# A change to a kernel

A Trainium2 kernel in raw Bass. Each change is traced through the code before it is run; then its result is given, and at the end why.

## The inputs

From the reference program:

~~~python
D_MODEL = 1024
BATCH = 1
SEQ = 512
DEPTH = 2
CHUNK = 64
Q_BLOCK = 128
MEM_LEN = 256
MLA_HEADS = 8
QK_NOPE_DIM = 64
QK_ROPE_DIM = 32
V_HEAD_DIM = 64
Q_LORA_RANK = 256
KV_LORA_RANK = 256
MLA_WIDTH = MLA_HEADS * V_HEAD_DIM
CONV_WIDTH = D_MODEL - MLA_WIDTH
CONV_TAPS = 31
IN_COLS = Q_LORA_RANK + KV_LORA_RANK + QK_ROPE_DIM + 2 * CONV_WIDTH
XA_HEADS = 4
XA_HEAD_DIM = D_MODEL // XA_HEADS
FFN_HIDDEN = ((8 * D_MODEL + 3 * 256 - 1) // (3 * 256)) * 256
ALPHA = (2.0 * DEPTH) ** 0.25
BETA = (8.0 * DEPTH) ** -0.25
ROPE_BASE = 10000.0
LN_EPS = 1e-5
RMS_EPS = 1e-6
DEPTH_2 = 1
HEAD_DIM = 64
ATTN_PAIRS = ((128, 1), (512, 4), (2048, 16))
ATTN_GROUPS = 3
ATTN_HEADS_PER_GROUP = 8
ATTN_BLOCK = 64
ROPE_THETA = 10000.0
RET_HEADS = 8
RET_QK_DIM = 64
RET_V_DIM = 128
RET_CHUNK = 128
MOE_GROUPS = 8
MOE_EXPERTS_PER_GROUP = 8
MOE_N_EXPERTS = MOE_GROUPS * MOE_EXPERTS_PER_GROUP
MOE_TOP_K = 2
MOE_HIDDEN = 512
MOE_BLOCK = 128
NORM_EPS = 1e-6
def setup_inputs(seed=0):
    out = dict(first_inputs(seed))
    for name, value in second_inputs(seed + 1).items():
        if name != "x":
            out[name + "_2"] = value
    return out
def setup_inputs(seed=0):
    import zlib
    import numpy as np
    out = dict(_drawn_inputs(seed))
    spreads = {}
    factors = {'mix_b_in': 4.368,
     'mla_q_norm': 8.0,
     'mla_kv_norm': 8.0,
     'conv_dw_b': 3.391,
     'conv_norm_g': 4.239,
     'conv_norm_b': 5.552,
     'norm_mix_w_2': 2.918,
     'b_branch_gate_2': 8.0,
     'ret_gn_w_2': 5.31,
     'norm_moe_w_2': 2.952,
     'moe_b_group_2': 6.906,
     'moe_b_expert_2': 7.187,
     'norm_final_w_2': 2.786}
    for name, (base, spread) in spreads.items():
        noise = np.random.default_rng([zlib.crc32(name.encode()), seed]).standard_normal(out[name].shape)
        drawn = base * np.exp(spread * noise) if base else spread * noise
        out[name] = jnp.asarray(drawn.astype(out[name].dtype))
    for name, factor in factors.items():
        out[name] = (out[name] * factor).astype(out[name].dtype)
    return out
~~~

## The kernel

This version passes the check below. Parts that the changes do not touch are left out, as marked.

~~~python
from contextlib import ExitStack, nullcontext
import numpy as np
import concourse.bass as bass
from concourse import mybir
F32 = mybir.dt.float32
F32R = mybir.dt.float32r
I32 = mybir.dt.int32
BF16 = mybir.dt.bfloat16
F16 = mybir.dt.float16
ALU = mybir.AluOpType
ACT = mybir.ActivationFunctionType
AX = mybir.AxisListType
P = 128
S = 512
NT = S // P
D = 1024
KD = D // P
# ... lines 18 to 21 left out
HEADS, NOPE, ROPE, VDIM = 8, 64, 32, 64
# ... lines 23 to 26 left out
TAPS = 31
# ... lines 28 to 37 left out
DIL = 4
WINDOWS = ((128, 1), (512, 4), (2048, 16))
RH, RQK, RV = 8, 64, 128
GROUPS, PER_GROUP = 8, 8
EXPERTS = GROUPS * PER_GROUP
# ... lines 43 to 49 left out
FAR = 1024.0
VCOLS = NG * P
PC_LAYER = 1 + 2 * CT + 4 + CT * TAPS + 3 * CT
PC_KR, PC_UA, PC_UG, PC_QN, PC_W = 0, 1, 1 + CT, 1 + 2 * CT, 5 + 2 * CT
# ... lines 54 to 65 left out
    def then_inc(self, semaphore, by):
        return self
class Lane:
# ... lines 69 to 73 left out
    def wait_ge(self, semaphore, value):
        if value and self.seen.get(semaphore, 0) < value:
            self.seen[semaphore] = value
            if self.engine is not None:
                self.engine.wait_ge(self.net.handles[semaphore], value)
    def tick(self, *mark):
        semaphore = f"{self.stage}_{self.name}_done"
        self.count += 1
        self.latest = (semaphore, self.count)
        self.net.note(mark, self.latest)
        return self.net.handles.get(semaphore), 1
    def lands(self, semaphore, *mark):
        self.net.landed[semaphore] = self.net.landed.get(semaphore, 0) + 16
        self.net.note(mark, (semaphore, self.net.landed[semaphore]))
        return self.net.handles.get(semaphore), 16
# ... lines 89 to 92 left out
    def matmul(self, *a, **k):
        return self.engine.matmul(*a, **k) if self.engine is not None else Nothing()
    def transpose(self, *a, **k):
        return self.engine.transpose(*a, **k) if self.engine is not None else Nothing()
    def activation(self, *a, **k):
        return self.engine.activation(*a, **k) if self.engine is not None else Nothing()
# ... lines 99 to 102 left out
    def tensor_tensor(self, *a, **k):
        return self.engine.tensor_tensor(*a, **k) if self.engine is not None else Nothing()
    def scalar_tensor_tensor(self, *a, **k):
        return self.engine.scalar_tensor_tensor(*a, **k) if self.engine is not None else Nothing()
    def tensor_tensor_reduce(self, *a, **k):
        return self.engine.tensor_tensor_reduce(*a, **k) if self.engine is not None else Nothing()
    def tensor_tensor_scan(self, *a, **k):
        return self.engine.tensor_tensor_scan(*a, **k) if self.engine is not None else Nothing()
# ... lines 111 to 120 left out
    def dma_start(self, *a, **k):
        return self.engine.dma_start(*a, **k) if self.engine is not None else Nothing()
# ... lines 123 to 128 left out
class Banks:
    def __init__(self, net):
        self.net, self.free = net, [(n, None) for n in range(8)]
    def take(self, e, *product):
        n, mark = self.free.pop(0)
# ... lines 134 to 139 left out
class Net:
# ... lines 141 to 153 left out
    def at(self, *mark):
        return self.marks.get(mark, (None, 0)) if self.counting else self.marks[mark]
    def bank(self, *product):
        return self.psum[self.bank_of[product]] if product in self.bank_of or not self.counting else self.psum[0]
    def semaphores(self):
        for stage in STAGES:
            for lane in LANES:
                if any(v[0] == f"{stage}_{lane}_done" for v in self.marks.values()):
                    self.semaphore(f"{stage}_{lane}_done")
        for name in self.landed:
            self.semaphore(name)
    def semaphore(self, name):
# ... lines 166 to 169 left out
        at = (self.nc.sbuf_base + 31) // 32 * 32
# ... lines 171 to 174 left out
    def rounded(self, x):
        return bass.AP(self.twins[x.tensor.name], x.offset, x.ap)
    def carve_from(self, offset):
        self.taken = offset
    def carve(self, name, *free, parts=P, dt=F32, twin=False):
        n = int(np.prod(free))
        words = -(-(n if dt in (F32, I32) else (n + 1) // 2) // 8) * 8
        at = self.work_at + 4 * self.taken
        self.taken += words
        assert self.taken <= WORK, self.taken / 256
        t = self.nc.alloc_sbuf_tensor_at(name, [parts, n], dt, offset=at)
        if twin:
            self.twins[t.name] = self.nc.alloc_sbuf_tensor_at(f"{name}_rounded", [parts, n], F32R, offset=at)
        v = t[:, :]
        if len(free) == 2:
            v = v.rearrange("p (a b) -> p a b", a=free[0])
        if len(free) == 3:
            v = v.rearrange("p (a b c) -> p a b c", a=free[0], b=free[1])
        if len(free) == 4:
            v = v.rearrange("p (a b c d) -> p a b c d", a=free[0], b=free[1], c=free[2])
        return v
    def memory(self):
# ... lines 197 to 218 left out
        self.xT = self.sb_twin("xT", [P, KD, S])
# ... lines 220 to 223 left out
        carve, carve_from = self.carve, self.carve_from
# ... lines 225 to 298 left out
        self.ks = [carve(f"ks{j}", NG, S) for j in range(2)]
# ... lines 300 to 341 left out
        self.mT = carve("mT", KD, S, twin=True)
        carve_from(merge_tail)
        self.mT_low = carve("mT_low", KD, S, twin=True)
        self.merge_gates = [carve(f"merge_gates{j}", S) for j in range(4)]
        assert self.taken <= XT_LOW_AT
        W = GROUPS + EXPERTS
        carve_from(ret_at)
        self.hn_low, self.hn_high = carve("hn_low", NT, D, twin=True), carve("hn_high", NT, D, twin=True)
# ... lines 350 to 356 stand in the diff
        self.down8, self.iota64 = carve("down8", 8), carve("iota64", EXPERTS)
        self.logits = carve("logits", NT, W)
# ... lines 359 to 362 left out
        self.extra, self.ends = (carve(n, EXPERTS) for n in ("extra", "ends"))
        self.first_local = carve("first_local", NT, 2)
# ... lines 365 to 371 left out
        self.chosen = [carve(f"chosen{j}", NT, 2, CAP, twin=True) for j in range(2)]
# ... lines 373 to 380 left out
        self.rank, self.wide = (carve(n, NT, EXPERTS) for n in ("rank", "wide"))
# ... lines 382 to 388 stand in the diff
        self.xeT = [carve(f"xeT{j}", KD, 2, CAP) for j in range(2)]
# ... lines 390 to 449 left out
        for half in range(2):
# ... lines 451 to 453 left out
        for half in range(2):
# ... lines 455 to 461 left out
        for half in range(2):
# ... lines 463 to 495 left out
    def load_piece(self, e, n):
        name, slot, marks = self.slots[n]
        w = self.plan[n][1]
        for mark in marks:
            e.wait_ge(*self.at(*mark))
        if n == self.up_pieces[EXPERTS - 1]["moe_w3_2"][0]:
            rows = KD // 2
            to = self.expert_piece(n)
            e.dma_start(to[:, 0:rows, :], w[:, 0:rows, :]).then_inc(*e.lands("last_w3_half_landed", "last_half"))
            e.dma_start(to[:, rows:, :], w[:, rows:, :]).then_inc(*e.lands(f"piece_{name}_landed", "landed", n))
            return
        e.dma_start(self.piece_flat(n).rearrange("p (t n) -> p t n", t=w.shape[1]), w).then_inc(*e.lands(f"piece_{name}_landed", "landed", n))
    def load_first_reused(self, e, n):
        halves = []
        for piece in (n, n + 1):
            name, _, marks = self.slots[piece]
            to, w, rows = self.expert_piece(piece), self.plan[piece][1], self.piece_rows(piece) // 2
            halves.append((piece, f"piece_{name}_landed", marks, to, w, rows))
        e.wait_ge(*self.at("half_used", 0))
        for piece, landed, _, to, w, rows in halves:
            e.dma_start(to[:, 0:rows, :], w[:, 0:rows, :]).then_inc(*e.lands(landed, "half_landed", piece))
        for piece, landed, marks, to, w, rows in halves:
# ... lines 518 to 521 left out
        before = -1 if n == self.early else self.split_rank[n] - 3
# ... lines 523 to 564 left out
    def product(self, e, out, lhs, rhs, kt, first=True, last=True):
# ... lines 566 to 576 left out
    def transposes(self, e, bank, blocks, width=P, lo=0):
# ... lines 578 to 583 left out
        at = slice(half * S // 2, (half + 1) * S // 2)
        return lambda k: (self.xT[:, k, at], self.xT_low[:, k, at])
    def two_by_halves_pe(self, e, n, banks, key, marks):
        for half in range(2):
# ... lines 588 to 618 left out
    def rows_to_T_act(self, e, key, i, dst, parts=(0, 4)):
        for b in parts:
            src = self.bank(key, i, b)[:, :].rearrange("p (j c) -> p j c", j=4)
            e.wait_ge(*self.at(key, "turned", i, b))
            self.high_of(e, dst[:, b:b + 4, i * P:(i + 1) * P], src).then_inc(*e.tick(key, "high", i, b))
    def rows_to_T_dve(self, e, key, i, dst, low, parts=(0, 4)):
        for b in parts:
            src = self.bank(key, i, b)[:, :].rearrange("p (j c) -> p j c", j=4)
# ... lines 627 to 664 left out
    def out_tile_pe(self, e, key, kt, lhs, lhs_ready, half, k0, n, i):
        rows = self.piece_rows(n)
        last = k0 + rows == kt
        bank = self.psum[self.bank_of[key, half, i]] if k0 else self.banks.take(e, key, half, i)
# ... lines 669 to 671 left out
        self.product(e, bank[:, :], lambda k: lhs(k0 + k, i), self.piece_cols(n, 0, BANK), rows,
                     first=(k0 == 0), last=last).then_inc(*e.tick(key, "sum", half, i, k0))
# ... lines 674 to 678 left out
        for half in range(2):
# ... lines 680 to 709 left out
    def project_out_dve(self, e, key, label, kt, scale, normed, x_from, after=None, begun=0, late=0):
        pieces = 2 * len(range(0, kt, SLOT // BANK))
        first = max(pieces // 2, 3 if normed else 0)
# ... lines 713 to 755 left out
        for name, dst, src in (("pos", self.pos_i, a["positions"][0].partition_broadcast(P)),
                               ("freq", self.freq, a["c_freq"]), ("cols", self.cols[:, :], a["cols"]),
                               ("swap_q", self.swap_q[:, :], a["c_swap_q"]), ("mask_q", self.mask_q, a["c_mask_q"])):
# ... lines 759 to 818 left out
        bank = self.banks.take(e, "q_turn", layer, g)
# ... lines 820 to 827 left out
        bank = self.banks.take(e, "q_swap", layer, g)
# ... lines 829 to 833 left out
        bank = self.banks.take(e, "q", layer, h // 2)
# ... lines 835 to 837 left out
        bank = self.banks.take(e, "k", layer, h // 2)
# ... lines 839 to 852 left out
    def head_act(self, e, layer, h):
        rows = slice(h % 2 * NOPE, (h % 2 + 1) * NOPE)
# ... lines 855 to 865 left out
    def head_dve(self, e, layer, h):
        rows = slice(h % 4 * ROPE, (h % 4 + 1) * ROPE)
# ... lines 868 to 883 left out
        l, banks, at = layer, self.banks, self.at
# ... lines 885 to 929 left out
        bank = banks.take(e, "kr_swap", l)
# ... lines 931 to 1005 left out
        bank = self.banks.take(e, "zT", layer, i)
# ... lines 1007 to 1028 left out
    def half_values_pe(self, e, layer, u):
# ... lines 1030 to 1039 left out
        self.product(e, self.bank("mem_v", layer, q, m)[:, 0:2 * P],
                     lambda k: self.memT[:, k0 + k, m * P:(m + 1) * P], lambda k: cols(k0 + k), KD // 2,
                     first=(k0 == 0), last=(k0 > 0)).then_inc(*e.tick("pe", "mem_v", layer, q, m, k0))
# ... lines 1043 to 1068 left out
        l, at = layer, self.at
# ... lines 1070 to 1155 left out
        l, at = layer, self.at
# ... lines 1157 to 1238 left out
        bank = self.bank("zT", layer, i)
# ... lines 1240 to 1279 left out
        l, banks, at = layer, self.banks, self.at
# ... lines 1281 to 1359 left out
        l, at, a = layer, self.at, self.a
# ... lines 1361 to 1404 left out
        l, at = layer, self.at
# ... lines 1406 to 1497 left out
        for half in range(2):
# ... lines 1499 to 1552 left out
        l, at, a = layer, self.at, self.a
# ... lines 1554 to 1587 left out
        l, at = layer, self.at
# ... lines 1589 to 1631 left out
        for mark in ready:
# ... lines 1633 to 1657 left out
        bank = self.bank("a_qk", pair, n)
# ... lines 1659 to 1675 left out
        half, part, label = n // 4, n % 2, "retention gate"
# ... lines 1677 to 1689 left out
    def item_pe(self, e, pair, item):
# ... lines 1691 to 1710 left out
        bank, x = self.banks.take(e, "a_v", pair, n), self.x_tile(n)
        for part, piece in enumerate(self.held):
            rows = self.piece_rows(piece)
            e.wait_ge(*self.piece_ready(piece))
            ins = self.product(e, bank[:, 0:VCOLS], lambda k: x(part * rows + k), self.piece_cols(piece, 0, VCOLS), rows,
                               first=(part == 0), last=(part == 1))
# ... lines 1717 to 1724 left out
        half, label = n // 4, "retention gate"
# ... lines 1726 to 1785 left out
    def attention_pe(self, e):
# ... lines 1787 to 1790 left out
        for n in range(len(steps) + 1):
            first, second, others = self.items_beside(n)
# ... lines 1793 to 1826 left out
        bank = self.banks.take(e, "apT", n, 2)
# ... lines 1828 to 1832 left out
        bank = self.banks.take(e, "ay", pair) if r == 0 else self.bank("ay", pair)
# ... lines 1834 to 1847 left out
    def attention_act(self, e):
        e.begin("attention")
        a, at = self.a, self.at
# ... lines 1851 to 1857 left out
        for n in range(len(steps) + 1):
            first, second, others = self.items_beside(n)
# ... lines 1860 to 1880 left out
        at = 4 * ((2 * n + hh) % 4)
# ... lines 1882 to 1894 left out
    def attention_dve(self, e):
# ... lines 1896 to 1899 left out
        for n in range(len(steps)):
            first, second, others = self.items_beside(n)
# ... lines 1902 to 1941 left out
        for half in range(2):
# ... lines 1943 to 1958 left out
        bank = self.banks.take(e, "rs", h, j)
# ... lines 1960 to 1967 left out
        banks, at = self.banks, self.at
# ... lines 1969 to 1998 left out
        bank = self.banks.take(e, label, c4)
# ... lines 2000 to 2010 left out
        for name, dst, src in (("ahead", self.ahead, a["c_ahead"]), ("behind", self.behind, a["c_behind"]),
                               ("cos", self.cos_r, a["c_cos_a"]),
                               ("sin", self.sin_r, a["c_sin_a"]),
                               ("decays", self.root[:, 0:2, :], a["decays"].partition_broadcast(P))):
            e.dma_start(dst, src).then_inc(*e.lands("side_loads", "r_tables", name))
        self.load_norm(e, "ret_norm", a["ret_gn_w_2"][0], None, "ffn1b", "normed", NT - 1)
    def retention_act(self, e):
        e.begin("retention")
        at = self.at
# ... lines 2020 to 2036 left out
        for half in range(2):
# ... lines 2038 to 2046 left out
        for half in range(2):
# ... lines 2048 to 2056 left out
        for h in range(RH):
# ... lines 2058 to 2060 left out
            for i in range(NT):
                dst = self.head_rows(i, h)
# ... lines 2063 to 2103 left out
        at = (NT - 1 - j) * P
# ... lines 2105 to 2110 left out
    def retention_dve(self, e):
        e.begin("retention")
        at = self.at
# ... lines 2114 to 2153 left out
        for half in range(2):
            rows = self.y_ret[half]
# ... lines 2156 to 2167 left out
        for h in range(RH):
# ... lines 2169 to 2186 left out
            for i in range(NT):
                dst = self.head_rows(i, h)
# ... lines 2189 to 2194 left out
    def retention_pool(self, e):
        e.begin("retention")
        e.dma_start(self.slot_table.rearrange("(b c) o -> b (c o)", c=CAP),
                    self.a["c_no_row"].rearrange("(b c) o -> b (c o)", c=CAP)).then_inc(*e.lands("no_rows", "no_rows"))
# ... lines 2199 to 2214 left out
    def merge_pe(self, e):
        e.begin("merge")
        banks, at = self.banks, self.at
        y_of = {"attention": (lambda k: (self.y_attT[:, k, :], self.y_attT_low[k]), NT, [("ay_split", pair) for pair in range(4)]),
                "retention": (lambda k: (self.y_retT[:, k, :], self.y_retT_low[:, k, :]), KD, self.x_marks("y_retT"))}
        for c0, branch in self.merge_groups():
# ... lines 2221 to 2233 left out
            for c in (c0, c0 + 1):
                bank = banks.take(e, "m_branch", branch, c)
                e.wait_ge(*self.piece_ready(n))
                for mark in ready:
                    e.wait_ge(*at(*mark))
# ... lines 2239 to 2252 left out
        at = self.at
# ... lines 2254 to 2277 left out
        at = self.at
# ... lines 2279 to 2303 left out
        self.project_out_dve(e, "merge_out", "mixer out", KD, 1.0, False, lambda i: ("ffn1b", "normed", i), normed)
# ... lines 2305 to 2335 stand in the diff
            ins = e.transpose(bank[:, 0:P], self.ident[:, :], self.ident[:, :])
        ins.then_inc(*e.tick("pe", key))
        self.banks.give((key,), "pe", key)
# ... lines 2339 to 2345 stand in the diff
    def rows_to_T_pe_f32(self, e, i):
        for b in (0, 4):
            bank = self.banks.take(e, "hnT", i, b)
            e.wait_ge(*self.at("moe_norm", "rms", i))
            self.transposes(e, bank, [self.hn_low[:, i, (b + j) * P:(b + j + 1) * P] for j in range(4)]).then_inc(
                *e.tick("pe", "hnT", i, b))
            self.banks.give(("hnT", i, b), "hnT", i, b)
    def router_act(self, e):
        e.begin("router")
        a, at = self.a, self.at
        e.wait_ge(*at("m_sum", KD - 1))
        for name, dst, src in (("tri", self.tri, a["c_tri"]),
                               ("w", self.router_w, a["router_w"].rearrange("(p t) n -> p t n", p=P)),
                               ("b", self.router_b, a["router_b"].partition_broadcast(P)),
# ... lines 2360 to 2368 stand in the diff
        self.hn_turned_act(e, NT - 1)
# ... lines 2370 to 2372 left out
    def hn_split_dve(self, e, i):
        e.wait_ge(*self.at("pe", "hnT", i, 4))
        e.wait_ge(*self.at("hn_high", i))
        self.low_of(e, self.hn_low[:, i, :], self.hn_low[:, i, :], self.hn_high[:, i, :]).then_inc(*e.tick("hn_split", i))
    def hn_turned_act(self, e, i):
        for b in (0, 4):
            e.wait_ge(*self.at("pe", "hnT", i, b))
            e.activation(self.xT[:, b:b + 4, i * P:(i + 1) * P],
                         self.bank("hnT", i, b)[:, :].rearrange("p (j c) -> p j c", j=4), ACT.Copy).then_inc(
                *e.tick("hnT", i, b))
    def router_pool(self, e):
# ... lines 2384 to 2386 left out
        e.memset(self.ones, 1.0).then_inc(*e.tick("ones"))
        for i in range(NT):
            self.root_pool(e, i, 1, "moe_norm", i)
    def first_best(self, e, out, scores, best):
# ... lines 2391 to 2395 left out
        e.tensor_tensor(self.t8, scores, best.unsqueeze(2).broadcast_to([P, NT, 8]), ALU.is_equal).then_inc(*e.tick())
# ... lines 2397 to 2401 left out
        e.tensor_tensor(out, down, top.unsqueeze(2).broadcast_to([P, NT, 8]), ALU.is_equal).then_inc(*e.tick())
    def row(self, x, n):
        return x.unsqueeze(1).broadcast_to([P, NT, n])
    def router_dve(self, e):
        e.begin("router")
        at = self.at
        W = GROUPS + EXPERTS
        logits, oh_g, ohs, wide = self.logits, self.oh_g, self.ohs, self.wide
        gmax, m1, m2 = self.v4[0], self.v4[3], self.v4[4]
        e.wait_ge(*at("router_tables", "iota"))
        e.tensor_copy(self.spread_room(self.slot_order), self.spread(self.iota64)).then_inc(*e.tick())
        e.wait_ge(*e.own())
        e.tensor_scalar(self.from_far, self.slot_order, -1.0, FAR, ALU.mult, ALU.add).then_inc(*e.tick())
        for i in range(1, NT):
            self.hn_split_dve(e, i)
        e.wait_ge(*at("pe", "router"))
        e.tensor_tensor(logits, self.bank("router")[:, 0:NT * W].rearrange("p (i w) -> p i w", i=NT),
                        self.row(self.router_b, W), ALU.add).then_inc(*e.tick("logits"))
        self.first_best(e, oh_g, logits[:, :, 0:GROUPS], gmax)
        e.wait_ge(*e.own())
        e.tensor_tensor(wide.rearrange("p i (e g) -> p i e g", e=PER_GROUP),
                        logits[:, :, GROUPS:].rearrange("p i (g e) -> p i e g", g=GROUPS),
                        oh_g.unsqueeze(2).broadcast_to([P, NT, PER_GROUP, GROUPS]), ALU.mult).then_inc(*e.tick())
# ... lines 2425 to 2431 left out
        self.first_best(e, ohs[1], s8, m2)
# ... lines 2433 to 2439 stand in the diff
        ranks = self.bank("rank")[:, 0:NT * EXPERTS].rearrange("p (i e) -> p i e", i=NT)
        e.scalar_tensor_tensor(out=self.first_local, in0=self.both[:, :, 0:2], scalar=FAR, in1=ranks[:, :, 0:2],
                               op0=ALU.mult, op1=ALU.subtract).then_inc(*e.tick("first_local"))
        e.wait_ge(*e.own())
        self.chosen_dve(e, 0, self.first_local)
        e.scalar_tensor_tensor(out=self.local.rearrange("p i e -> p (i e)"), in0=self.both.rearrange("p i e -> p (i e)"),
                               scalar=FAR, in1=self.bank("rank")[:, 0:NT * EXPERTS], op0=ALU.mult,
                               op1=ALU.subtract).then_inc(*e.tick("local"))
    def spread(self, slots):
        return slots.rearrange("p (a d b) -> p d b a", a=4, d=2)
    def spread_room(self, columns):
        return columns.rearrange("p (d b a) -> p d b a", d=2, b=8)
    def ranked_dve(self, e):
        rank, gmax, m1, m2, d_ = self.rank, self.v4[0], self.v4[3], self.v4[4], self.v4[5]
        e.tensor_tensor(self.g8, self.logits[:, :, 0:GROUPS], gmax.unsqueeze(2).broadcast_to([P, NT, 8]),
                        ALU.subtract).then_inc(*e.tick("g8"))
        e.tensor_tensor(d_, m2, m1, ALU.subtract).then_inc(*e.tick("apart"))
        e.tensor_copy(rank.rearrange("p i e -> p (i e)"), self.bank("rank")[:, 0:NT * EXPERTS]).then_inc(
            *e.tick("rank_copied"))
    def counts_dve(self, e):
        at = self.at
        ends, extra = self.ends, self.extra
        count = self.bank("count")[:, 0:EXPERTS]
        e.wait_ge(*at("pe", "count"))
        e.tensor_scalar(extra, count, float(CAP), None, ALU.is_gt).then_inc(*e.tick())
        for m in range(2, S // CAP):
            e.wait_ge(*e.own())
# ... lines 2467 to 2473 stand in the diff
        e.wait_ge(*e.own())
        e.tensor_tensor(self.e15, ends.unsqueeze(1).broadcast_to([P, MORE, EXPERTS]),
                        self.iota64[:, 0:MORE].unsqueeze(2).broadcast_to([P, MORE, EXPERTS]), ALU.is_le).then_inc(*e.tick())
        e.wait_ge(*e.own())
        e.tensor_reduce(self.more_f[:, 0:MORE], self.e15, AX.X, ALU.add).then_inc(*e.tick())
        e.wait_ge(*e.own())
        e.tensor_scalar(self.more_f[:, 0:MORE], self.more_f[:, 0:MORE], float(EXPERTS - 1), None, ALU.min).then_inc(*e.tick())
        e.wait_ge(*e.own())
        e.tensor_copy(self.more_f[:, MORE:MORE + 1], ends[:, EXPERTS - 1:EXPERTS]).then_inc(*e.tick())
        e.wait_ge(*e.own())
        e.tensor_copy(self.more_i, self.more_f).then_inc(*e.tick("more"))
    def gates_dve(self, e):
        at = self.at
# ... lines 2487 to 2504 left out
    def picks_dve(self, e, n):
        pick = self.picks[n]
        e.wait_ge(*e.own())
        e.tensor_tensor(pick.rearrange("p i (g e) -> p i g e", g=GROUPS),
                        self.oh_g.unsqueeze(3).broadcast_to([P, NT, GROUPS, PER_GROUP]),
                        self.ohs[n].unsqueeze(2).broadcast_to([P, NT, GROUPS, PER_GROUP]), ALU.mult).then_inc(*e.tick())
        self.picked_dve(e, self.v4[7 + 2 * n], n, self.rank)
        self.picked_dve(e, self.v4[8 + 2 * n], n, self.row(self.iota64, EXPERTS))
    def slots_dve(self, e, n):
        rk, ex, bg, fl = self.v4[7 + 2 * n], self.v4[8 + 2 * n], self.v4[11], self.v4[12]
        self.picked_dve(e, bg, n, self.row(self.begins, EXPERTS))
        e.wait_ge(*e.own())
        e.tensor_scalar(fl, rk, float(CAP), None, ALU.is_ge).then_inc(*e.tick())
        e.wait_ge(*e.own())
        e.scalar_tensor_tensor(out=bg, in0=bg, scalar=float(EXPERTS - 1), in1=ex, op0=ALU.add,
                               op1=ALU.subtract).then_inc(*e.tick())
        e.wait_ge(*e.own())
        e.tensor_tensor(bg, bg, fl, ALU.mult).then_inc(*e.tick())
        e.wait_ge(*e.own())
        e.tensor_tensor(bg, bg, ex, ALU.add).then_inc(*e.tick())
        e.wait_ge(*e.own())
        e.scalar_tensor_tensor(out=self.slot_f[n], in0=bg, scalar=float(CAP), in1=rk, op0=ALU.mult,
# ... lines 2527 to 2540 stand in the diff
                                   start=(i == 0 and part == 0), stop=(i == NT - 1 and part == 1))
            ins.then_inc(*e.tick("pe", "rows", q, half))
            self.banks.give(("rows", q, half), "rows", q, half)
    def rows_T_pe(self, e, q):
        for half in range(2):
            bank = self.banks.take(e, "xeT", q, half)
            e.wait_ge(*self.at("rows", q, half))
            self.transposes(e, bank, [self.rows[:, half * BANK + j * P:half * BANK + (j + 1) * P] for j in range(4)]
                            ).then_inc(*e.tick("pe", "xeT", q, half))
            self.banks.give(("xeT", q, half), "xeT", q, half)
    def hidden_pe(self, e, n, wg, wu):
        self.banks.take(e, "hidden", n)
        for half in range(2):
# ... lines 2554 to 2560 left out
        bank, x = self.bank("hidden", n), self.xeT[n // 2 % 2]
# ... lines 2562 to 2569 left out
    def hidden_T_pe(self, e, n):
        bank = self.banks.take(e, "ehidT", n)
        e.wait_ge(*self.at("hidden", n))
        self.transposes(e, bank, [self.hids[n % 2][:, j * P:(j + 1) * P] for j in range(EH // P)], CAP, CAP).then_inc(
            *e.tick("pe", "ehidT", n))
        self.banks.give(("ehidT", n), "ehidT", n)
    def out_pe(self, e, n, wd):
        bank, hT = self.banks.take(e, "out", n), self.ehidT[n % 2]
# ... lines 2578 to 2586 left out
    def upper(self, pieces):
        views = [self.expert_piece(p) for p in pieces]
        rows = KD // len(views)
        return lambda k: views[k // rows][:, k % rows, :]
    def experts_pe(self, e):
# ... lines 2592 to 2595 left out
        p01, p2h0, h12, memory = self.pair_slots
# ... lines 2597 to 2602 left out
        self.add_slot("12", h12, high[1], high[2])
        self.add_slot("xT", self.xT[:, :, :].rearrange("p k s -> p (k s)"), ("pe", "router"))
# ... lines 2605 to 2629 stand in the diff
        self.upper_pe(e, last - 1)
        self.last_upper_pe(e, last)
        self.lower_pe(e, last - 1)
        self.hidden_T_pe(e, last)
        self.lower_pe(e, last)
# ... lines 2635 to 2638 left out
        for half in range(2):
# ... lines 2640 to 2648 left out
    def slot_index_pe(self, e):
        bank = self.banks.take(e, "slot_index")
        e.wait_ge(*self.at("slot_rows"))
        e.transpose(bank[:, 0:BLOCKS], self.slot_rows.rearrange("b h c -> b (h c)"), self.ident[0:BLOCKS, 0:BLOCKS]).then_inc(
            *e.tick("pe", "slot_index"))
        self.banks.give(("slot_index",), "slot_index")
    def upper_pe(self, e, ex):
        gate, up = self.up_pieces[ex]["moe_w1_2"], self.up_pieces[ex]["moe_w3_2"]
        for piece in gate + up:
            e.wait_ge(*self.at("landed", piece))
        self.hidden_pe(e, ex, self.upper(gate), self.upper(up))
        for piece in gate + up:
            self.release(e, piece)
    def lower_pe(self, e, ex):
        d = self.down_pieces[ex]
# ... lines 2664 to 2671 stand in the diff
    def silu_act(self, e, n):
        e.wait_ge(*self.at("pe", "hidden", n))
        if n >= 2:
            e.wait_ge(*self.at("hidden", n - 2))
        e.activation(self.silus[n % 2], self.bank("hidden", n)[0:CAP, :], ACT.Silu).then_inc(*e.tick("e_silu", n))
    def hidden_T_act(self, e, n):
        e.wait_ge(*self.at("pe", "ehidT", n))
        e.activation(self.ehidT[n % 2].rearrange("p a b -> p (a b)"), self.bank("ehidT", n)[:, 0:4 * CAP],
                     ACT.Copy).then_inc(*e.tick("ehidT", n))
    def out_act(self, e, n):
        e.wait_ge(*self.at("pe", "out", n))
        if n >= OUTS:
            e.wait_ge(*self.at("stored", n - OUTS))
        else:
            e.wait_ge(*self.at("slots", 1))
        e.activation(self.outs[n % OUTS], self.bank("out", n)[:, :], ACT.Copy).then_inc(*e.tick("out", n))
    def out_pool(self, e, n, semaphore):
# ... lines 2689 to 2691 left out
        e.indirect_dma_start(out=self.y_rows[:, :], in_=self.outs[n % OUTS], in_offset=None,
                             out_offset=bass.IndirectOffsetOnAxis(ap=self.slot_index[:, n:n + 1], axis=0),
                             bounds_check=2 * 2 * S - 1, oob_is_err=False).then_inc(
            *e.lands(f"{semaphore}{n % OUTS}", "stored", n))
    def experts_pool(self, e):
        e.begin("experts")
        e.wait_ge(*self.at("no_rows"))
        e.wait_ge(*self.at("router_tables", "iota"))
# ... lines 2700 to 2706 left out
        for at in range(2 * NT):
# ... lines 2708 to 2717 left out
        e.activation(self.v4[5], self.v4[5], ACT.Exp).then_inc(*e.tick("apart_exp"))
    def experts_act(self, e):
# ... lines 2720 to 2738 stand in the diff
        self.silu_act(e, last - 1)
        self.hidden_T_act(e, last - 1)
        self.silu_act(e, last)
        self.hidden_T_act(e, last)
        self.out_act(e, last - 1)
        self.out_act(e, last)
    def rows_T_dve(self, e, q):
        for half in range(2):
            e.wait_ge(*self.at("pe", "xeT", q, half))
            e.tensor_copy(self.xeT[q % 2][:, 4 * half:4 * half + 4, :, :].rearrange("p a b c -> p (a b c)"),
                          self.bank("xeT", q, half)[:, :]).then_inc(*e.tick("xeT", q, half))
    def hidden_dve(self, e, n):
        e.wait_ge(*self.at("e_silu", n))
        if n >= 2:
            e.wait_ge(*self.at("pe", "ehidT", n - 2))
        out = self.hids[n % 2].rearrange("p (t a) -> p t a", t=EH // P)
        silu, up = (v.rearrange("p (a t) -> p t a", t=EH // P)
                    for v in (self.silus[n % 2], self.bank("hidden", n)[CAP:2 * CAP, :]))
        e.tensor_tensor(out, silu, up, ALU.mult).then_inc(
            *e.tick("hidden", n))
    def slot_index_dve(self, e):
        e.wait_ge(*self.at("slot_table"))
        for half in range(2):
            e.tensor_scalar(self.spread_room(self.slot_rows[:, half, :]), self.spread(self.slots_in), float(half), None,
                            ALU.add).then_inc(*(e.tick("slot_rows") if half else e.tick()))
        e.wait_ge(*self.at("pe", "slot_index"))
# ... lines 2765 to 2793 stand in the diff
        for j in range(MORE):
            n = EXPERTS + j
            if j % 2 == 0:
                self.gather_pe(e, n // 2)
                self.rows_T_pe(e, n // 2)
# ... lines 2799 to 2811 left out
    def more_dve(self, e):
        e.begin("more")
        for j in range(MORE):
            n = EXPERTS + j
            if j % 2 == 0:
                self.more_chosen_dve(e, n)
                self.rows_T_dve(e, n // 2)
            self.hidden_dve(e, n)
    def chosen_dve(self, e, q, local):
        for i in range(NT):
# ... lines 2822 to 2828 stand in the diff
        for n in (first, first + 1):
            base = float(n * CAP)
            for i in range(NT):
                ch, tmp = self.chosen[q % 2][:, i, n - first, :], self.e15[:, i, 0:CAP]
                e.wait_ge(*e.own())
                e.tensor_scalar(self.rounded(ch), self.slot_order, base, self.slot_f[0][:, i:i + 1], ALU.add,
                                ALU.is_equal).then_inc(*e.tick())
                e.wait_ge(*e.own())
# ... lines 2837 to 2843 stand in the diff
            self.out_pool(e, EXPERTS + j, "more_sent")
    def more_sp(self, e):
        for j in range(MORE):
            for n, (view, name) in enumerate(zip(self.more_views, ("moe_w1_2", "moe_w3_2", "moe_w2_2"))):
# ... lines 2848 to 2854 left out
                src = w[bass.ds(ex, 1), :, :].rearrange("o (p t) n -> p (o t) n", p=P)
                e.dma_start(view, src).then_inc(
# ... lines 2857 to 2859 left out
        before, latest = dict(e.seen), e.latest
# ... lines 2861 to 2868 left out
    def combine_act(self, e):
        e.begin("combine")
        e.wait_ge(*self.at("pe", "rows", EXPERTS // 2 - 1, 1))
# ... lines 2872 to 3009 left out
        for lo, half in blocks:
# ... lines 3011 to 3097 left out
~~~

## The check

Each version is built for the chip and then run in the instruction-level simulator with its race detector on. The run must end, and the outputs must be finite and agree with the reference within bounds. A version can fail by a data race, a semaphore race, a deadlock, NaN or inf, wrong values, a read of memory that it has not written, or a refusal by the build. The simulator fills memory that was never written with NaN and refuses most reads of bytes that still belong to an earlier tile.

## Change 1, to the kernel above

~~~diff
--- before.py
+++ after.py
@@ -350,7 +350,7 @@
         rows_at = self.taken
         assert rows_at == merge_tail
         carve_from(merge_tail + KD * S)
-        self.tri, self.ones = carve("tri", P), carve("ones", P)
+        self.tri, self.ones = (carve(n, P, twin=True) for n in ("tri", "ones"))
         router_at = self.taken
         self.router_w = carve("router_w", KD, W)
         self.router_b = carve("router_b", W)
@@ -382,7 +382,7 @@
         carve_from(0)
         self.outs = [carve(f"outs{j}", BANK) for j in range(OUTS - 1)]
         self.ehidT = [carve(f"ehidT{j}", EH // P, CAP) for j in range(2)]
-        self.both, self.local = (carve(n, NT, EXPERTS) for n in ("both", "local"))
+        self.both, self.local = carve("both", NT, EXPERTS, twin=True), carve("local", NT, EXPERTS)
         assert self.taken <= SLOT
         carve_from(rows_at)
         self.rows = carve("rows", D)
@@ -2305,31 +2305,39 @@
     def router_pe(self, e):
         e.begin("router")
         banks, at = self.banks, self.at
-        W = GROUPS + EXPERTS
         bank = banks.take(e, "router")
         e.wait_ge(*at("router_tables", "iota"))
         for i in range(NT):
             if i % 2 == 0:
                 self.rows_to_T_pe_f32(e, 2 + i // 2)
-            for b in (0, 4):
-                e.wait_ge(*at("hnT", i, b))
-            for k in range(KD):
-                ins = e.matmul(bank[:, i * W:(i + 1) * W], self.xT[:, k, i * P:(i + 1) * P], self.router_w[:, k, :],
-                               start=(k == 0), stop=(k == KD - 1))
-            ins.then_inc(*(e.tick("pe", "router") if i == NT - 1 else e.tick()))
+            if i != 2:
+                self.logits_pe(e, bank, i, range(KD))
+            if i == 1:
+                self.logits_pe(e, bank, 2, range(KD // 4))
+            if i == 2:
+                self.logits_pe(e, bank, 2, range(KD // 4, KD))
         banks.give(("router",), "logits")
         self.keep_busy_pe(e, "busy_routing", 50)
         bank = banks.take(e, "rank")
         e.wait_ge(*at("both"))
-        e.wait_ge(*at("ones"))
-        both = self.both.rearrange("p i e -> p (i e)")
-        e.matmul(bank[:, 0:NT * EXPERTS], self.tri, both, start=True, stop=False).then_inc(*e.tick())
+        e.wait_ge(*at("counting_units", "tri"))
+        e.wait_ge(*at("counting_units", "ones"))
+        both, ones = self.rounded(self.both.rearrange("p i e -> p (i e)")), self.rounded(self.ones)
+        e.matmul(bank[:, 0:NT * EXPERTS], self.rounded(self.tri), both, start=True, stop=False).then_inc(*e.tick())
         for n in range(1, NT):
-            ins = e.matmul(bank[:, n * EXPERTS:NT * EXPERTS], self.ones, both[:, 0:(NT - n) * EXPERTS], start=False,
+            ins = e.matmul(bank[:, n * EXPERTS:NT * EXPERTS], ones, both[:, 0:(NT - n) * EXPERTS], start=False,
                            stop=(n == NT - 1))
         ins.then_inc(*e.tick("pe", "rank"))
         banks.give(("rank",), "rank_copied")
-        self.keep_busy_pe(e, "busy_ranked", 12)
+        self.count_pe(e)
+    def logits_pe(self, e, bank, i, ks):
+        W = GROUPS + EXPERTS
+        for b in (0, 4):
+            e.wait_ge(*self.at("hnT", i, b))
+        for k in ks:
+            ins = e.matmul(bank[:, i * W:(i + 1) * W], self.xT[:, k, i * P:(i + 1) * P], self.router_w[:, k, :],
+                           start=(k == 0), stop=(k == KD - 1))
+        ins.then_inc(*(e.tick("pe", "router") if (i, ks[-1]) == (NT - 1, KD - 1) else e.tick()))
     def keep_busy_pe(self, e, key, count):
         bank = self.banks.take(e, key)
         for _ in range(count):
@@ -2339,7 +2347,7 @@
     def count_pe(self, e):
         bank = self.banks.take(e, "count")
         for j in range(NT):
-            ins = e.matmul(bank[:, 0:EXPERTS], self.ones, self.both[:, j, :], start=(j == 0),
+            ins = e.matmul(bank[:, 0:EXPERTS], self.rounded(self.ones), self.rounded(self.both[:, j, :]), start=(j == 0),
                            stop=(j == NT - 1))
         ins.then_inc(*e.tick("pe", "count"))
         self.banks.give(("count",), "counted")
@@ -2360,9 +2368,13 @@
                                ("down", self.down8, a["c_down8"].partition_broadcast(P)),
                                ("assign", self.assign, a["c_assign"]),
                                ("iota", self.iota64, a["c_iota64"].partition_broadcast(P))):
-            e.dma_start(dst, src).then_inc(*e.lands("side_loads", "router_tables", name))
+            e.dma_start(dst, src).then_inc(*e.lands("units_load" if name == "tri" else "side_loads", "router_tables", name))
         for i in range(NT):
             self.square_act(e, i, self.hn_high[:, i, :], "moe_norm", ("merge_out", "added", 1, i))
+            if i == 0:
+                for name, units, mark in (("tri", self.tri, ("router_tables", "tri")), ("ones", self.ones, ("ones",))):
+                    e.wait_ge(*at(*mark))
+                    e.activation(self.rounded(units), units, ACT.Copy).then_inc(*e.tick("counting_units", name))
             if i:
                 self.hn_turned_act(e, i - 1)
                 self.hn_high_act(e, i - 1)
@@ -2433,7 +2445,7 @@
         e.wait_ge(*e.own())
         e.tensor_tensor(self.t8, ohs[0], ohs[1], ALU.add).then_inc(*e.tick())
         e.wait_ge(*e.own())
-        e.tensor_tensor(self.both.rearrange("p i (g e) -> p i g e", g=GROUPS),
+        e.tensor_tensor(self.rounded(self.both.rearrange("p i (g e) -> p i g e", g=GROUPS)),
                         oh_g.unsqueeze(3).broadcast_to([P, NT, GROUPS, PER_GROUP]),
                         self.t8.unsqueeze(2).broadcast_to([P, NT, GROUPS, PER_GROUP]), ALU.mult).then_inc(*e.tick("both"))
         e.wait_ge(*at("pe", "rank"))
@@ -2467,7 +2479,7 @@
             e.scalar_tensor_tensor(out=extra, in0=count, scalar=float(m * CAP), in1=extra, op0=ALU.is_gt,
                                    op1=ALU.add).then_inc(*(e.tick("counted") if m == S // CAP - 1 else e.tick()))
         e.wait_ge(*e.own())
-        e.wait_ge(*at("ones"))
+        e.wait_ge(*at("counting_units", "ones"))
         e.tensor_tensor_scan(ends, self.ones[:, 0:EXPERTS], extra, 0.0, ALU.mult, ALU.add).then_inc(*e.tick())
         e.wait_ge(*e.own())
         e.tensor_tensor(self.begins, ends, extra, ALU.subtract).then_inc(*e.tick())
@@ -2527,14 +2539,14 @@
                                op1=ALU.add).then_inc(*e.tick())
         e.wait_ge(*e.own())
         e.tensor_copy(self.slot_i[n], self.slot_f[n]).then_inc(*e.tick("slots", n))
-    def gather_pe(self, e, q):
+    def gather_pe(self, e, q, halves=(0, 1)):
         ch = self.chosen[q % 2]
-        for half in range(2):
+        for half in halves:
             bank = self.banks.take(e, "rows", q, half)
-            e.wait_ge(*self.at("chosen", q))
             for i in range(NT):
                 e.wait_ge(*self.at("hn_split", i))
             for i in range(NT):
+                e.wait_ge(*self.at("chosen", q, i))
                 for part, hn in enumerate((self.hn_high, self.hn_low)):
                     ins = e.matmul(bank[:, :], self.rounded(ch[:, i, :, :].rearrange("p a c -> p (a c)")),
                                    self.rounded(hn[:, i, half * BANK:(half + 1) * BANK]),
@@ -2605,25 +2617,30 @@
         assert len(self.slots) == self.dense + FIRST_PIECES
         self.gather_pe(e, 0)
         self.rows_T_pe(e, 0)
-        self.count_pe(e)
         self.upper_pe(e, 0)
         self.upper_pe(e, 1)
         self.hidden_T_pe(e, 0)
+        self.gather_pe(e, 1)
         self.lower_pe(e, 0)
-        self.gather_pe(e, 1)
+        self.hidden_T_pe(e, 1)
         self.rows_T_pe(e, 1)
-        self.hidden_T_pe(e, 1)
         self.lower_pe(e, 1)
-        for n in range(3, EXPERTS - 1):
-            if n % 2 == 0:
-                self.gather_pe(e, n // 2)
+        self.upper_pe(e, 2)
+        self.gather_pe(e, 2, (0,))
+        self.hidden_T_pe(e, 2)
+        self.gather_pe(e, 2, (1,))
+        self.lower_pe(e, 2)
+        self.slot_index_pe(e)
+        self.upper_pe(e, 3)
+        self.rows_T_pe(e, 2)
+        self.hidden_T_pe(e, 3)
+        for n in range(5, EXPERTS - 1):
             self.upper_pe(e, n - 1)
             if n % 2 == 0:
                 self.rows_T_pe(e, n // 2)
-            if n == 5:
-                self.slot_index_pe(e)
-            if n > 3:
-                self.lower_pe(e, n - 2)
+            self.lower_pe(e, n - 2)
+            if n % 2:
+                self.gather_pe(e, (n + 1) // 2)
             self.hidden_T_pe(e, n - 1)
         last = EXPERTS - 1
         self.lower_pe(e, last - 2)
@@ -2664,8 +2681,8 @@
         e.wait_ge(*self.at("landed", d))
         self.out_pe(e, ex, self.expert_piece(d))
         self.release(e, d)
-    def rows_act(self, e, q):
-        for half in range(2):
+    def rows_act(self, e, q, halves=(0, 1)):
+        for half in halves:
             e.wait_ge(*self.at("pe", "rows", q, half))
             e.activation(self.rows[:, half * BANK:(half + 1) * BANK], self.bank("rows", q, half)[:, :],
                          ACT.Copy).then_inc(*e.tick("rows", q, half))
@@ -2720,19 +2737,25 @@
         e.begin("experts")
         self.rows_act(e, 0)
         self.silu_act(e, 0)
+        self.silu_act(e, 1)
         self.hidden_T_act(e, 0)
-        self.silu_act(e, 1)
+        self.rows_act(e, 1)
         self.out_act(e, 0)
-        self.rows_act(e, 1)
         self.hidden_T_act(e, 1)
         self.out_act(e, 1)
         self.gates_act(e)
-        for n in range(3, EXPERTS - 1):
-            if n % 2 == 0:
-                self.rows_act(e, n // 2)
+        self.silu_act(e, 2)
+        self.rows_act(e, 2, (0,))
+        self.hidden_T_act(e, 2)
+        self.rows_act(e, 2, (1,))
+        self.out_act(e, 2)
+        self.silu_act(e, 3)
+        self.hidden_T_act(e, 3)
+        for n in range(5, EXPERTS - 1):
             self.silu_act(e, n - 1)
-            if n > 3:
-                self.out_act(e, n - 2)
+            self.out_act(e, n - 2)
+            if n % 2:
+                self.rows_act(e, (n + 1) // 2)
             self.hidden_T_act(e, n - 1)
         last = EXPERTS - 1
         self.out_act(e, last - 2)
@@ -2765,29 +2788,32 @@
         e.tensor_copy(self.slot_index, self.bank("slot_index")[:, 0:BLOCKS]).then_inc(*e.tick("slot_index"))
     def experts_dve(self, e):
         e.begin("experts")
-        for n in range(EXPERTS + 1):
-            if 0 < n < EXPERTS and n % 2 == 0:
-                e.wait_ge(*self.at("local"))
-                if n >= 4:
-                    e.wait_ge(*self.at("pe", "rows", n // 2 - 2, 1))
-                self.chosen_dve(e, n // 2, self.local[:, :, n:n + 2])
-            if n == 0:
-                self.ranked_dve(e)
-                self.picks_dve(e, 0)
-                self.picks_dve(e, 1)
-            if n >= 1:
-                self.hidden_dve(e, n - 1)
-            if n < EXPERTS and n % 2 == 0:
+        self.ranked_dve(e)
+        self.picks_dve(e, 0)
+        self.rows_T_dve(e, 0)
+        self.picks_dve(e, 1)
+        self.counts_dve(e)
+        self.slots_dve(e, 0)
+        self.hidden_dve(e, 0)
+        self.slots_dve(e, 1)
+        self.later_chosen_dve(e, 1)
+        self.hidden_dve(e, 1)
+        self.rows_T_dve(e, 1)
+        for n in range(3, EXPERTS + 1):
+            if n % 2 and n + 1 < EXPERTS:
+                self.later_chosen_dve(e, (n + 1) // 2)
+            self.hidden_dve(e, n - 1)
+            if n % 2 == 0 and n < EXPERTS:
                 self.rows_T_dve(e, n // 2)
-            if n == 0:
-                self.counts_dve(e)
-                self.slots_dve(e, 0)
-            if n == 1:
-                self.slots_dve(e, 1)
-            if n == 4:
+            if n == 3:
                 self.slot_index_dve(e)
             if n == 5:
                 self.gates_dve(e)
+    def later_chosen_dve(self, e, q):
+        e.wait_ge(*self.at("local"))
+        if q >= 2:
+            e.wait_ge(*self.at("pe", "rows", q - 2, 1))
+        self.chosen_dve(e, q, self.local[:, :, 2 * q:2 * q + 2])
     def more_pe(self, e):
         e.begin("more")
         views = self.more_views
@@ -2822,7 +2848,7 @@
             e.tensor_tensor(self.rounded(self.chosen[q % 2][:, i, :, :]),
                             self.from_far.unsqueeze(1).broadcast_to([P, 2, CAP]),
                             local[:, i, :].unsqueeze(2).broadcast_to([P, 2, CAP]),
-                            ALU.is_equal).then_inc(*(e.tick("chosen", q) if i == NT - 1 else e.tick()))
+                            ALU.is_equal).then_inc(*e.tick("chosen", q, i))
     def more_chosen_dve(self, e, first):
         q = first // 2
         e.wait_ge(*self.at("pe", "rows", q - 2, 1))
@@ -2837,7 +2863,7 @@
                 e.tensor_scalar(tmp, self.slot_order, base, self.slot_f[1][:, i:i + 1], ALU.add, ALU.is_equal).then_inc(*e.tick())
                 e.wait_ge(*e.own())
                 e.tensor_tensor(self.rounded(ch), self.rounded(ch).bitcast(F32), tmp, ALU.add).then_inc(
-                    *(e.tick("chosen", q) if (n, i) == (first + 1, NT - 1) else e.tick()))
+                    *(e.tick("chosen", q, i) if n == first + 1 else e.tick()))
     def more_pool(self, e):
         e.begin("more")
         for j in range(MORE):
~~~

### Trace

1. Diff in order.
   - `tri`, `ones` and `both` gain F32R twins at their own offsets.
   - `router_pe` splits the logits of row tile 2 into k 0..1 and k 2..7. The counting matmuls read rounded views, `busy_ranked` goes, and `count_pe` moves into the router stage.
   - `tri` lands on a new semaphore `units_load`. ACT rounds `tri` and `ones` in place.
   - DVE writes `both` rounded, and the scan waits on `("counting_units","ones")`.
   - `gather_pe` and `rows_act` take halves. `chosen` is marked per (q, i).
   - The PE, ACT and DVE expert orders change together. `more_chosen_dve` ticks per i.

2. Twins. `carve` places the second tensor at the same `at`, and `taken` grows once, so there is no space growth. `rounded` looks up `x.tensor.name`. The views passed are `self.tri`, `self.ones`, `self.both[:, j, :]` and rearranges of `both`, all on twinned names. Values are 0 and 1, exact under rounding. The rank matmuls write FP32 PSUM columns 0..255 of one bank.

3. Are the rounded bytes written before PE reads them? `tri`: the ACT DMA increments `units_load` to 16, ACT waits on that mark, copies in place, and ticks `counting_units tri`. `ones`: the Pool memset ticks `ones`, ACT waits, copies and ticks. PE waits on both ticks. `both`: DVE writes it through `rounded`, ticks `both`, and PE waits. The DVE scan reads `ones` and now waits for the ACT copy, which closes the in-place race.

4. Does removing tri from `side_loads` create an ambiguous wait? `iota` is still the last DMA of that loop, so its mark is the full total of the remaining ones. `units_load` has one DMA, and its full 16 is waited for, as the Trainium skill's DMA page demands. `semaphores()` makes a handle for every name in `landed`.

5. Can ACT stall at i == 0? It waits for Pool's `ones`, whose memset stands before `root_pool(0)` in Pool's stream. ACT's square of tile 0 is issued earlier. No loop appears in the printed lines.

6. Logits. i=0: transposes of tile 2, then columns 0..71. i=1: columns 72..143, then tile 2 with k 0,1 (start at k=0) into 144..215. i=2: transposes of tile 3, in other banks, then k 2..7 with stop at 7. i=3: its start comes only after tile 2's group has ended. By the Trainium skill's PSUM page a start clears the bank's bits, so an open group would be harmed. Here no start falls between tile 2's two parts, since the transposes go to banks taken separately. The `("pe","router")` tick is given at (3, 7) only.

7. Does waiting for `hnT` 2 before transposing tile 3 deadlock? ACT turns tile 2 at its i=3, after `square_act(3)`, which waits for `merge_out added 1 3`. That comes from the merge stage, not from the tile 3 transposes. Closed.

8. Banks, as a FIFO of 8. Takes from rank on: rank, count, rows00, rows01, xeT00, xeT01, hidden0, hidden1; then ehidT0 takes rank's bank (`rank_copied`, first in DVE's experts) and rows10 takes count's bank (`counted`). DVE reaches `counted` before `hidden_dve(0)`, which precedes hidden_T 0 on PE. Later: rows20 on rows10's bank, rows21 on out0's, out2 on ehidT1's, slot_index on xeT10's, xeT20 on out1's, rows31 on slot_index's. Each frees from an earlier action.

9. Start of experts.
   - PE: gather0, T0, upper0, upper1, hidden_T0, gather1, lower0, hidden_T1, T1, lower1, upper2.
   - ACT: rows0, silu0, silu1, hT0, rows1, out0, hT1, out1, gates, silu2. Same sequence.
   - DVE: picks0, rows_T0, picks1, counts, slots0, hidden0, slots1, chosen1, hidden1, rows_T1.
   - gather1 needs chosen1, which on DVE stands behind rows_T0, counts and `hidden0`, whose PE and ACT inputs all come before gather1. out0 needs `slots 1`, reachable after hidden0. No cycle.

10. Middle. PE gather2 half 0, hidden_T2, gather2 half 1, lower2, slot_index, upper3, T2, hidden_T3; ACT rows2 (0), hT2, rows2 (1), out2, silu3, hT3. DVE n=3: chosen2, hidden2, slot_index; n=4: hidden3, rows_T2. DVE's wait for `pe slot_index` needs lower2, which needs hidden2, already given. If out2 must wait for a store, that store needs `slot_index`, and PE reaches it without out2. Closed.

11. Tail. n=61: PE gather 31, ACT rows 31, DVE chosen 31. n=62: upper61, T31, lower60, hidden_T61. DVE n=63 makes no chosen because 64 < 64 is false; n=64 gives hidden63. Every q from 1 to 31 appears once on each engine.

12. Shared buffers. `rows` is single. rows_act(q) waits for gather q's tick, and PE issues T(q-1) before gather q: T1 before gather2, T2 before gather3 at n=5, T3 before gather4 at n=7. Matmuls complete in program order by the Trainium skill's TensorE page, so the tick covers the transposes. `ehidT[n%2]`: lower n-2 precedes hidden_T n (lower0 before 2, lower2 before 4). `xeT[q%2]`: T3 follows upper3 and upper5. `chosen[q%2]` waits for rows q-2 half 1. `hids` waits for ehidT n-2.

13. Chosen marks. Gather waits for (q, i) before each tile i. In `more_chosen_dve` the tick falls at n == first+1, after both columns of tile i are written. Another reader of `("chosen", q)` is not printed.

14. DVE reorder. picks1 after rows_T0 opens with `e.own()`. counts_dve writes `extra` from a PSUM count it waits for. silu0 and silu1 may now run beside picks1 and counts. The aliasing of silus and picks is in left-out lines. xeT, carved after `carve_from(rows_at)`, follows `rows`, which starts 4096 words below `tri`; a picks overlap is not shown.

15. Release order. lower2 now releases its piece before upper3. Slot assignment lies in left-out lines; one swap of adjacent experts stays within a stream several pieces deep, but this cannot be fully counted.

16. Weighing. No printed line gives a fault. The riskiest new access is PE's read of the in-place rounded `ones` and `tri`, closed by the `counting_units` waits. Residual risk lies in piece-slot order and hidden aliases. The forecast is a pass.

Verdict before the run: it passes the check (chance of passing: 81 in 100).

### Result

The version read memory that it had not written, or went out of bounds.

~~~text
RuntimeError: Attempt to read data for sbuf tensor both_253 (id: 230) accessed memory that's potentially conflicting with
  - both_rounded_254 (line 187, 
~~~

## Trying a fix

The message, cut after `line 187,`, refuses a read of `both_253` (id 230) because its bytes now belong to `both_rounded_254`, the twin that `carve` allocates at the same offset. Change 1 made DVE write the product through `self.rounded(self.both...)`. After PE's rank tick, DVE still reads the F32 tensor in the `first_local` operation, and again in the `local` operation. Equal offsets and exact 0, 1 values do not make the two tensors one tensor. The scan repeats the slip: ACT writes the twin of `ones`, then `self.ones[:, 0:EXPERTS]` is read. A repair must read the tensor last written, with dtype F32. Mending the readers keeps the rounded matmul operands; `more_chosen_dve` already uses `self.rounded(ch).bitcast(F32)`. ACT's own reads of `tri` and `ones` precede their rounded writes.

~~~diff
--- before.py
+++ after.py
@@ -2451,9 +2451,10 @@
         e.wait_ge(*at("pe", "rank"))
         ranks = self.bank("rank")[:, 0:NT * EXPERTS].rearrange("p (i e) -> p i e", i=NT)
-        e.scalar_tensor_tensor(out=self.first_local, in0=self.both[:, :, 0:2], scalar=FAR, in1=ranks[:, :, 0:2],
+        e.scalar_tensor_tensor(out=self.first_local, in0=self.rounded(self.both[:, :, 0:2]).bitcast(F32), scalar=FAR, in1=ranks[:, :, 0:2],
                                op0=ALU.mult, op1=ALU.subtract).then_inc(*e.tick("first_local"))
         e.wait_ge(*e.own())
         self.chosen_dve(e, 0, self.first_local)
-        e.scalar_tensor_tensor(out=self.local.rearrange("p i e -> p (i e)"), in0=self.both.rearrange("p i e -> p (i e)"),
+        e.scalar_tensor_tensor(out=self.local.rearrange("p i e -> p (i e)"),
+                               in0=self.rounded(self.both.rearrange("p i e -> p (i e)")).bitcast(F32),
                                scalar=FAR, in1=self.bank("rank")[:, 0:NT * EXPERTS], op0=ALU.mult,
                                op1=ALU.subtract).then_inc(*e.tick("local"))
@@ -2481,5 +2482,6 @@
         e.wait_ge(*e.own())
         e.wait_ge(*at("counting_units", "ones"))
-        e.tensor_tensor_scan(ends, self.ones[:, 0:EXPERTS], extra, 0.0, ALU.mult, ALU.add).then_inc(*e.tick())
+        e.tensor_tensor_scan(ends, self.rounded(self.ones[:, 0:EXPERTS]).bitcast(F32), extra, 0.0, ALU.mult,
+                             ALU.add).then_inc(*e.tick())
         e.wait_ge(*e.own())
         e.tensor_tensor(self.begins, ends, extra, ALU.subtract).then_inc(*e.tick())
~~~

All three DVE reads now name the twin that was last written, and the bitcast keeps the operand an F32 one with the same offsets and strides. Values, waits, ticks and space are unchanged. The new risk is small: `bitcast` on a three-dimensional slice, where the printed precedent uses a flat one. The larger risk is what the early stop hid: reads of `ones` or `both` in left-out lines, or aliases met by the new expert order. A pass is likely. Chance of passing: 85 in 100.

The patched version passed the check.

The run confirms that the three reads through the twins satisfy the simulator, race detector included; the patched version was not run on a chip. The patch gives up nothing of change 1 and adds no wait. It quiets the check: each read has the address, element size and order that it had before. The `ones` hunk had no run of its own, so its need is not proven. The printed lines show no further place to mend.

## Why change 1 failed

The rule that decides the case comes from the message: bytes last written under one tensor's name may not, by most reads, these DVE reads among them, be read under the name of another tensor at the same offset. The message names tensors but no instruction, so the read for `first_local`, the first plain one, is only the likely one. Before the change, the printed write and reads of `both` all used the plain name.

The repair changes only the name: same address, 4-byte elements, values 0 and 1. Order held already, since PE waits on `both` and DVE waits on PE's `rank` tick. So by the code only the checker objects, and the edit satisfies it without moving a byte.

The trace in hindsight. Step 3 went wrong. It traced `both` only to PE's matmuls and never visited its two DVE readers. For `ones` it wrote "The DVE scan reads `ones` and now waits for the ACT copy, which closes the in-place race": the ordering is right, but the name under which the bytes were last written was not checked. Step 2 had already noted that a twin is a second tensor at the same `at`.

The printed code shows the convention in `more_chosen_dve`, where what is written as `self.rounded(ch)` is read back as `self.rounded(ch).bitcast(F32)`. Listing every remaining use of `self.both` and `self.ones` against that line would have exposed three mismatched reads.

Step 16's "No printed line gives a fault" is therefore false. The access it ranked riskiest, PE's read of the rounded units, was already written and read under one name. The bank assignments of step 8 hold on a recount, and the patched version's pass bears out its forecast about waits and banks.

To carry over. When a change redirects a buffer's write to an aliased twin tensor, list every later reader of that buffer on every engine and check that each one reads through the name last written. A semaphore wait orders the bytes but does not satisfy this checker.
